# Reload of the parked GLA branch output in three column pieces into its low-part buffer, with the waits for the hi/lo split reworked

A Trainium2 kernel in raw Bass, reviewed for correctness before it was run.

## The reference

~~~python
import math
import jax, jax.numpy as jnp
from jax import lax
import numpy as np
D_MODEL = 1024
BATCH = 1
SEQ = 1024
DEPTH = 1
DEC_BATCH = 1
DEC_SEQ = 32
PAST_LEN = 256
CHUNK = 64
Q_BLOCK = 128
EPS = 1e-6
DA_HEADS = 4
DA_DK = 64
DA_DV = 2 * DA_DK
DA_QK = DA_HEADS * 2 * DA_DK
DA_WIDTH = DA_HEADS * DA_DV
GLA_HEADS = 4
GLA_DK = 64
GLA_DV = 128
GLA_KW = GLA_HEADS * GLA_DK
GLA_VW = GLA_HEADS * GLA_DV
GLA_GATE_RANK = 16
GLA_TAU = 16.0
IN_SIZES = (DA_QK, DA_QK, DA_WIDTH, DA_WIDTH, GLA_KW, GLA_KW, GLA_VW, GLA_VW, GLA_GATE_RANK, 2 * D_MODEL)
D_IN = sum(IN_SIZES)
kernel_name = "hybrid_diffattn_gla_streaming_step"
def rmsnorm(x, g):
    xf = x.astype(jnp.float32)
    y = xf * lax.rsqrt(jnp.mean(xf * xf, axis=-1, keepdims=True) + EPS)
    return (y * g.astype(jnp.float32)).astype(x.dtype)
def project(x, g_in, w_in, w_alpha_up, b_alpha):
    bsz, t, _ = x.shape
    xn = rmsnorm(x, g_in)
    h = xn @ w_in
    split_points = [int(o) for o in np.cumsum(IN_SIZES)[:-1]]
    dq, dk, dv, dg, gq, gk, gv, gg, ga, mg = jnp.split(h, split_points, axis=-1)
    dq = dq.reshape(bsz, t, DA_HEADS, 2, DA_DK)
    dk = dk.reshape(bsz, t, DA_HEADS, 2, DA_DK)
    dv = dv.reshape(bsz, t, DA_HEADS, DA_DV)
    gq = gq.reshape(bsz, t, GLA_HEADS, GLA_DK) * (GLA_DK ** -0.5)
    gk = gk.reshape(bsz, t, GLA_HEADS, GLA_DK)
    gv = gv.reshape(bsz, t, GLA_HEADS, GLA_DV)
    log_a = jax.nn.log_sigmoid((ga @ w_alpha_up + b_alpha).astype(jnp.float32)) / GLA_TAU
    log_a = log_a.reshape(bsz, t, GLA_HEADS, GLA_DK)
    return dq, dk, dv, dg, gq, gk, gv, gg, log_a, mg
def diff_lambda(lq1, lk1, lq2, lk2, lam_init):
    f32 = jnp.float32
    return (jnp.exp(jnp.sum(lq1.astype(f32) * lk1.astype(f32)))
            - jnp.exp(jnp.sum(lq2.astype(f32) * lk2.astype(f32))) + lam_init)
def diff_attend(q, k, v, lam, mask):
    s = jnp.einsum('bqhmd,bkhmd->bhmqk', q, k).astype(jnp.float32) * (DA_DK ** -0.5)
    if mask is not None:
        s = jnp.where(mask, s, -jnp.inf)
    p = jax.nn.softmax(s, axis=-1)
    a = p[:, :, 0] - lam * p[:, :, 1]
    return jnp.einsum('bhqk,bkhv->bqhv', a.astype(v.dtype), v)
def diff_attend_prompt(q, k, v, lam):
    bsz, t = q.shape[0], q.shape[1]
    nqb = t // Q_BLOCK
    qb = jnp.moveaxis(q.reshape(bsz, nqb, Q_BLOCK, DA_HEADS, 2, DA_DK), 1, 0)
    key_chunk = jnp.arange(t) // CHUNK
    def one_block(args):
        qblk, i = args
        q_chunk = (i * Q_BLOCK + jnp.arange(Q_BLOCK)) // CHUNK
        mask = key_chunk[None, :] <= q_chunk[:, None]
        return diff_attend(qblk, k, v, lam, mask)
    o = lax.map(one_block, (qb, jnp.arange(nqb)))
    return jnp.moveaxis(o, 0, 1).reshape(bsz, t, DA_HEADS, DA_DV)
def gla_chunk(S, q, k, v, log_a):
    f32 = jnp.float32
    qf, kf, vf = q.astype(f32), k.astype(f32), v.astype(f32)
    c = q.shape[1]
    b = jnp.cumsum(log_a, axis=1)
    causal = jnp.tril(jnp.ones((c, c), dtype=bool))
    rel = b[:, :, None] - b[:, None, :]
    decay = jnp.exp(jnp.where(causal[None, :, :, None, None], rel, -jnp.inf))
    att = jnp.einsum('bthk,bshk,btshk->bhts', qf, kf, decay)
    o = (jnp.einsum('bhts,bshv->bthv', att, vf)
         + jnp.einsum('bthk,bhkv->bthv', qf * jnp.exp(b), S))
    b_last = b[:, -1]
    k_dec = kf * jnp.exp(b_last[:, None] - b)
    S_new = jnp.exp(b_last)[..., None] * S + jnp.einsum('bshk,bshv->bhkv', k_dec, vf)
    return S_new, o
def gla_prompt(q, k, v, log_a):
    bsz, t = q.shape[0], q.shape[1]
    n = t // CHUNK
    def to_chunks(a):
        return jnp.moveaxis(a.reshape(bsz, n, CHUNK, *a.shape[2:]), 1, 0)
    S0 = jnp.zeros((bsz, GLA_HEADS, GLA_DK, GLA_DV), jnp.float32)
    S_fin, o = lax.scan(lambda S, xs: gla_chunk(S, *xs), S0,
                        (to_chunks(q), to_chunks(k), to_chunks(v), to_chunks(log_a)))
    return S_fin, jnp.moveaxis(o, 0, 1).reshape(bsz, t, GLA_HEADS, GLA_DV)
def merge_branches(x, oa, ob, da_gate, gla_gate, merge_logits, da_norm_g, gla_norm_g,
                   lam_init, w_branch_a, w_branch_b, w_out):
    bsz, t, _ = x.shape
    oa = rmsnorm(oa.astype(x.dtype), da_norm_g) * (1.0 - lam_init)
    oa = oa.reshape(bsz, t, DA_WIDTH) * jax.nn.silu(da_gate)
    ob = rmsnorm(ob.astype(x.dtype), gla_norm_g).reshape(bsz, t, GLA_VW) * jax.nn.silu(gla_gate)
    g_a, g_b = jnp.split(jax.nn.sigmoid(merge_logits), 2, axis=-1)
    mixed = g_a * (oa @ w_branch_a) + g_b * (ob @ w_branch_b)
    return x + mixed @ w_out
def setup_inputs(seed: int = 0) -> dict:
    key = jax.random.key(seed)
    ks = jax.random.split(key, 20)
    f32 = jnp.float32
    nrm = lambda k, shape, s: (jax.random.normal(k, shape, f32) * s)
    return {
        "x_prompt": nrm(ks[0], (BATCH, SEQ, D_MODEL), 1.0),
        "x_sample": nrm(ks[1], (DEC_BATCH, DEC_SEQ, D_MODEL), 1.0),
        "cache_k": nrm(ks[2], (DEPTH, DEC_BATCH, PAST_LEN, DA_HEADS, 2, DA_DK), 1.0),
        "cache_v": nrm(ks[3], (DEPTH, DEC_BATCH, PAST_LEN, DA_HEADS, DA_DV), 1.0),
        "state_gla": nrm(ks[4], (DEPTH, DEC_BATCH, GLA_HEADS, GLA_DK, GLA_DV), 1.0),
        "norm_in_g": 1.0 + nrm(ks[5], (DEPTH, D_MODEL), 0.02),
        "w_in": nrm(ks[6], (DEPTH, D_MODEL, D_IN), D_MODEL ** -0.5),
        "w_alpha_up": nrm(ks[7], (DEPTH, GLA_GATE_RANK, GLA_KW), GLA_GATE_RANK ** -0.5),
        "b_alpha": nrm(ks[8], (DEPTH, GLA_KW), 0.1),
        "lambda_q1": nrm(ks[9], (DEPTH, DA_DK), 0.1),
        "lambda_k1": nrm(ks[10], (DEPTH, DA_DK), 0.1),
        "lambda_q2": nrm(ks[11], (DEPTH, DA_DK), 0.1),
        "lambda_k2": nrm(ks[12], (DEPTH, DA_DK), 0.1),
        "da_norm_g": 1.0 + nrm(ks[13], (DEPTH, DA_DV), 0.02),
        "gla_norm_g": 1.0 + nrm(ks[14], (DEPTH, GLA_DV), 0.02),
        "w_branch_a": nrm(ks[15], (DEPTH, DA_WIDTH, D_MODEL), DA_WIDTH ** -0.5),
        "w_branch_b": nrm(ks[16], (DEPTH, GLA_VW, D_MODEL), GLA_VW ** -0.5),
        "w_out": nrm(ks[17], (DEPTH, D_MODEL, D_MODEL), D_MODEL ** -0.5),
        "norm_final_g": 1.0 + nrm(ks[18], (D_MODEL,), 0.02),
    }
def reference(x_prompt, x_sample, cache_k, cache_v, state_gla, norm_in_g, w_in, w_alpha_up, b_alpha,
              lambda_q1, lambda_k1, lambda_q2, lambda_k2, da_norm_g, gla_norm_g,
              w_branch_a, w_branch_b, w_out, norm_final_g):
    xp, xs = x_prompt, x_sample
    kp_all, vp_all, sp_all, ks_all, vs_all, ss_all = [], [], [], [], [], []
    for l in range(DEPTH):
        lam_init = 0.8 - 0.6 * math.exp(-0.3 * l)
        lam = diff_lambda(lambda_q1[l], lambda_k1[l], lambda_q2[l], lambda_k2[l], lam_init)
        dq, dk, dv, dg, gq, gk, gv, gg, log_a, mg = project(xp, norm_in_g[l], w_in[l], w_alpha_up[l], b_alpha[l])
        oa = diff_attend_prompt(dq, dk, dv, lam)
        s_p, ob = gla_prompt(gq, gk, gv, log_a)
        xp = merge_branches(xp, oa, ob, dg, gg, mg, da_norm_g[l], gla_norm_g[l], lam_init,
                            w_branch_a[l], w_branch_b[l], w_out[l])
        kp_all.append(dk)
        vp_all.append(dv)
        sp_all.append(s_p.astype(x_prompt.dtype))
        dq, dk, dv, dg, gq, gk, gv, gg, log_a, mg = project(xs, norm_in_g[l], w_in[l], w_alpha_up[l], b_alpha[l])
        k_full = jnp.concatenate([cache_k[l], dk], axis=1)
        v_full = jnp.concatenate([cache_v[l], dv], axis=1)
        oa = diff_attend(dq, k_full, v_full, lam, None)
        s_s, ob = gla_chunk(state_gla[l].astype(jnp.float32), gq, gk, gv, log_a)
        xs = merge_branches(xs, oa, ob, dg, gg, mg, da_norm_g[l], gla_norm_g[l], lam_init,
                            w_branch_a[l], w_branch_b[l], w_out[l])
        ks_all.append(dk)
        vs_all.append(dv)
        ss_all.append(s_s.astype(state_gla.dtype))
    y_prompt = rmsnorm(xp, norm_final_g)
    y_sample = rmsnorm(xs, norm_final_g)
    new_k_prompt = jnp.stack(kp_all)
    new_v_prompt = jnp.stack(vp_all)
    new_gla_prompt = jnp.stack(sp_all)
    new_k_sample = jnp.stack(ks_all)
    new_v_sample = jnp.stack(vs_all)
    new_gla_sample = jnp.stack(ss_all)
    return (y_prompt, y_sample, new_k_prompt, new_v_prompt, new_gla_prompt, new_k_sample, new_v_sample, new_gla_sample)
_drawn_inputs = setup_inputs
def setup_inputs(seed=0):
    import zlib
    import numpy as np
    out = dict(_drawn_inputs(seed))
    spreads = {}
    factors = {'lambda_q1': 31.112,
     'lambda_k1': 45.773,
     'lambda_k2': 31.752,
     'da_norm_g': 37.558,
     'gla_norm_g': 30.898,
     'norm_final_g': 8.416,
     'lambda_q2': 8.0}
    for name, (base, spread) in spreads.items():
        noise = np.random.default_rng([zlib.crc32(name.encode()), seed]).standard_normal(out[name].shape)
        drawn = base * np.exp(spread * noise) if base else spread * noise
        out[name] = __import__('jax').numpy.asarray(drawn.astype(out[name].dtype))
    for name, factor in factors.items():
        out[name] = (out[name] * factor).astype(out[name].dtype)
    return out
~~~

## The kernel before

This version failed with a data race:

~~~text
RaceCondition: Single-core race (core 0)
WRITE(branch_out) without proper synchronization with prior op WRITE(da_branch_lo) that updates gla_branch_loaded to 16, but this WRITE only waited on gla_branch_loaded >= 0. The prior op is SDMA packets on HWDGE queue of SP (qSPDynamicHW) engines 0,1,2,3,4,5,6,7,8,9,10,11,12,13,14,15 (#92 on engine 0).
Prior Instruction I-199 :  SP DMACopy wait:S[gla_branch_stored]>=16 out=[dt.float32@da_branch_lo_set:[[4224, 128], [1, 4224]]] in=[dt.float32@gla_branch_scratch_set:[[4224, 128], [1, 4224]]] queue=qSPDynamicHW mode=Copy oob_is_err=True cce_op=AluOpType.bypass single_packet=False ant_dge_precooked=True  update:S[gla_branch_loaded]+=16
Current Instruction I-3643 : DVE TensorScalarPtr wait:S[turn_bank0_full]>=60 out=[dt.float32@branch_out_set+512:[[4224, 128], [1, 128]]] in=[dt.float32@turn_bank0_set:[[512, 128], [1, 128]], dt.float32@branch_norm_gains_set+2:[[4, 128], [1, 1]], dt.float32@da_gate0_set+512:[[1056, 128], [1, 128]]] op0=AluOpType.mult reverse0=False op1=AluOpType.mult reverse1=False apply_transpose=False is_tensor_scalar_addr=False is_scalar_tensor_tensor=True is_tensor_tensor_scan=False negate_second_output=False  update:S[turn_bank0_free]++1
~~~

Parts that the change does not touch are left out, as marked.

~~~python
from contextlib import ExitStack
import numpy as np
import concourse.bass as bass
from concourse import mybir
D = 1024
SEQ, DEC, PAST = 1024, 32, 256
T = SEQ + DEC
P = 128
KD_ = D // P
TT = SEQ // P
NTT = TT + 1
TH = T // 3
H = 4
DK, DV = 64, 128
GDK, GDV = 64, 128
RANK = 16
EPS = 1e-6
SCALE = DK ** -0.5
LAM_INIT = 0.8 - 0.6
NLEV = 7
NCO = 3
NFI = NLEV - NCO
MIDL = 4
KC = T + PAST
O_DQ, O_DK, O_DV, O_DG = 0, 512, 1024, 1536
O_GQ, O_GK, O_GV, O_GG = 2048, 2304, 2560, 3072
O_GA, O_MG = 3584, 3600
BIG = -1e30
DRAIN = (2, 3, 3, 2)
A_SPLITS = {0: 0, 1: 1, 3: 2, 6: 3, 8: 4, 10: 5, 11: 6, 13: 7, 15: 8, 17: 9, 19: 10}
LATE = [("b", 0), ("b", 1), ("b", 2), ("b", 3), ("a", 0), ("a", 1), ("o", 0), ("o", 1), ("a", 2), ("o", 2), ("o", 3), ("o", 4),
        ("a", 3), ("o", 5), ("o", 6), ("o", 7)]
STEPS = H * NTT
COLS = {"ga": O_GA, "gk": O_GK, "gq": O_GQ, "gv": O_GV, "gg": O_GG, "mg": O_MG,
        "dq": O_DQ, "dk": O_DK, "dv": O_DV, "dg": O_DG}
X_ORDER = """sq0 ms0 xn0 sq1 ms1 sq2 ms2 xn1 xn2 gain hi0 hi1 lo0 xt0,0 xt0,1 xt0,2 xt0,3 lo1 sq3 ms3 unit0,0,0
# ... lines 37 to 39 left out
XG = [range(3 * g, 3 * g + 3) for g in range(3)]
G_KEPT = 2 * 2 * 8 * P + NTT * 2 * GDV + 2 * T + 2 * P + 2 * NFI * 64 + 2 * 3 * P + 2 * T + NTT * 2 * P + 2 * P + 2 * P + NFI * 64 + 2 * P + 4 * GDV
REST = G_KEPT - (2 * 4 * P + 3 * T + 2 * KC + (NTT + 2) * DV + 3 * SEQ + 2 * TT * P + 3 * DV)
OSC = 2.0 ** -40
OCLAMP = 2.0 ** 60
LAM_BOUND = 2.0 ** 110
OINF = 2.0 ** 48
# ... lines 47 to 71 left out
def projection_tiles():
    return [(k, i, COLS[k] + P * i) for part in phases().values() for k, i in part]
def unit_no(t, th):
    return 2 * th + t if t < 2 else 3 * t + th
def units_done(t):
    return unit_no(t, 2) + 1
def stage_list(tiles):
    at = {(k, i): t for t, (k, i, _) in enumerate(tiles)}
# ... lines 80 to 87 left out
    def unit(kind, i, th):
# ... lines 89 to 103 left out
            stages.append(("ks", i, th))
        if th == 2:
            if kind in ("gg", "dg"):
                stages.append(("silu", t))
            elif kind in ("gv", "dv", "dk"):
                later.extend(("tokens", t, q) for q in range(3))
            elif kind == "dq" and i == 0:
                stages.append(("cload", 0))
            elif kind == "mg":
                stages.append(("mgout", t))
                if t == len(tiles) - 1:
                    stages.append(("gate", 1))
                elif t == len(tiles) - 2:
                    stages.append(("gate", 0))
        if t == len(tiles) - 1:
            branch.append(("bsplit", th))
    part = {name: [(k, i, th) for k, i in v for th in range(3)] for name, v in phases().items()}
    def shares(units, weights):
        out, done = [], 0
        for n in range(len(weights)):
            upto = round(len(units) * sum(weights[:n + 1]) / sum(weights))
            out.append(units[done:upto])
            done = upto
        return out
    for what in X_ORDER.split():
        name = what.rstrip("0123456789,")
        stages.append((name,) + tuple(int(v) for v in what[len(name):].split(",") if v))
    for n, u in enumerate(part["first"][6:]):
        unit(*u)
        if n < 3:
            stages.append((("la",), ("la2",), ("la3",))[n])
# ... lines 135 to 202 left out
            stages.append(("aQ",) + two)
        if branch:
            stages.append(branch.pop(0))
    def load(s):
        return sum(w * len(key_tiles((s - n) % NTT)) for n, w in ((0, 2), (1, 1), (2, 2)))
    b_units = [("b", f, th) for f in range(KD_) for th in range(3)]
    last = len(b_units) - sum(DRAIN)
    cost = [(u, 2) for u in part["att"]] + [(u, 1) for u in b_units[:last]]
    halves = [u for u, c in cost for _ in range(c)]
    fill, seen = [], set()
    for part_ in shares(halves, [100 - load(s) for s in range(STEPS)]):
        fill.append([u for u in dict.fromkeys(part_) if u not in seen])
        seen.update(part_)
    for s in range(STEPS):
        h, i = divmod(s, NTT)
        if s == NTT:
            stages.append(("obload",))
        if i == 4 and h + 1 < H:
            stages.append(("vload", h + 1))
        more = [("asplit", s - STEPS + 2)] if s >= STEPS - 2 else []
        step(s, fill[s], more)
        assert not (s == STEPS - 3 and part["att"][-1] not in seen)
    flush()
    for n in range(3):
        units = b_units[last:last + DRAIN[n]]
        last += DRAIN[n]
        step(STEPS + n, units, [("asplit", 2), ("asplit", 3)] if n == 0 else [("asplit", 4)] if n == 1 else [])
    stages.append(("asplit", 5))
    for u in b_units[last:]:
        unit(*u)
    for v in range(3 * KD_):
        if v % 3 == 0 and v < 3 * KD_ - 6:
# ... lines 235 to 239 left out
def branch_pieces():
    return [(h, 0, T, NTT) for h in range(H - 1)] + [(H - 1, TH * th, TH * (th + 1), -(-TH * (th + 1) // P)) for th in range(3)]
def hybrid_kernel(nc, a, o):
    F = mybir.dt.float32
    R = mybir.dt.float32r
    ALU = mybir.AluOpType
    ACT = mybir.ActivationFunctionType
    AX = mybir.AxisListType
    tiles = projection_tiles()
    stages = stage_list(tiles)
    NP_ = len(tiles)
# ... lines 251 to 253 left out
    NFT = 2
# ... lines 255 to 280 left out
    tanh_dram = nc.dram_tensor("merge_tanh_scratch", (16, P, T), F, kind="Internal").ap()
    ob_dram = nc.dram_tensor("gla_branch_scratch", (P, H * T), F, kind="Internal").ap()
    ctx = ExitStack()
    with ctx:
        def sem(name):
            return ctx.enter_context(nc.semaphore(name))
        def keep(name, shape, dt=F):
            return ctx.enter_context(nc.sbuf_tensor(name, shape, dt))
# ... lines 289 to 298 left out
        FT = [keep(f"feature_stage{s}", [P, T]) for s in range(NFT)]
        inner = ExitStack()
        OAB = inner.enter_context(nc.sbuf_tensor("branch_out", [P, H, T], F))
        inner.close()
        BLA = keep("da_branch_lo", [P, H, T], R)
        stat = keep("stats", [P, 64])
        sm = keep("softmax_stats", [P, 4, 8])
        def region(build):
            inner = ExitStack()
            got = build(lambda name, shape, dt=F: inner.enter_context(nc.sbuf_tensor(name, shape, dt)))
            inner.close()
            return got
        def region_a(kind):
            inner = ExitStack()
            def al(name, shape, dt=R):
                return inner.enter_context(nc.sbuf_tensor(name, shape, dt))
# ... lines 315 to 320 left out
            return inner, got
        inner, (MB, BHB, BLB) = region_a("gla_branch")
        inner.close()
        inner, (MXH, WOH1, WOL1) = region_a("mixed")
# ... lines 325 to 329 left out
        g = region(lambda al: dict(
            E=[al(f"decays{s}", [P, 8, P]) for s in range(2)], QE=[al(f"q_decayed{s}", [P, 8, P]) for s in range(2)],
            GV=al("gla_v", [P, NTT, 2 * GDV]), GG=al("gla_gate", [P, 2, T]),
            KDT=[al(f"k_to_end{s}", [P, P]) for s in range(2)], ML=al("level_scores", [P, 2, NFI, 64]),
            KSQ=al("square_junk", [P, 2, GDV]), AT=al("gla_scores", [P, 2, P]), ON=al("gla_out", [P, 2, GDV]),
            GK=al("gla_k", [P, T]), GQ=al("gla_q", [P, T]), LA=al("log_alpha", [P, NTT, 2 * P]),
            LAH=al("log_alpha_hi", [P, P], R), LAL=al("log_alpha_lo", [P, P], R),
            GM=al("running_sums", [P, 2, P], R), MK=al("level_masks", [P, NFI, 64]), CM=al("coarse_mask", [P, P]),
            BC=al("log_decay", [P, P]),
            S=al("state", [P, 2, GDV]), SS=al("state_sample", [P, 2, GDV]),
            GA=al("gate_rank", [2 * RANK + 1, T]), WU=al("w_alpha", [2 * RANK + 1, 2 * P]),
            LW=al("log_alpha_work", [P, NTT * 2 * P])))
        def attention(al):
            low = dict(
                QD=[al(f"q_stacked{s}", [P, 4, P], R) for s in range(2)],
                GATE=[al(f"da_gate{s}", [P, T]) for s in range(2)], Q1=al("da_q1", [P, T]), K1=al("k_stacked1", [P, 2, KC], R),
                V1=al("da_v1", [P, NTT + 2, DV]),
                P0=[al(f"probs0_{s}", [P, SEQ]) for s in range(2)], P1=al("probs1", [P, SEQ]),
                AT=[al(f"probsT{s}", [P, TT, P]) for s in range(2)],
                OS=al("da_out", [P, DV]), OC=al("da_out_scaled", [P, DV]), ONA=al("da_out_normed", [P, DV]))
            al("recurrent_rest", [P, REST])
            high = dict(
                Q0=al("da_q0", [P, T]), K0=al("k_stacked0", [P, 2, KC], R), V0=al("da_v0", [P, NTT + 2, DV]),
                CK=al("cache_k_stage", [P, 2, P]), TM=al("tokens_stage", [P, NTT, P]))
            both = {**low, **high}
            return {**both, **{x: [both[x + "0"], both[x + "1"]] for x in "QKV"}}
        t_ = region(attention)
        OBS = BLA[:, :, :].bitcast(F)
        GMF = g["LW"][:, 0:2 * P].rearrange("p (l t) -> p l t", l=2)
        LW9 = g["LW"][:, :].rearrange("p (i f) -> p i f", i=NTT)
        def final_products(al):
            got = al("mixed_lo", [P, KD_, T], R), al("w_out_hi0", [P, KD_, 512], R)
            mix0 = al("mix_work0", [P, TH])
            w_lo0 = al("w_out_lo0", [P, KD_, 512], R)
            got += (al("da_branch_hi", [P, H, T], R), w_lo0)
            al("gate_place", [P, G_KEPT + 2 * P + NTT * P + T + 2 * KC + (NTT + 2) * DV - KD_ * T - 2 * KD_ * 512 - TH - H * T])
            return got + ([mix0, al("mix_work1", [P, TH])],)
        MXL, WOH0, BHA, WOL0, mixw = region(final_products)
        WOH, WOL = (WOH0, WOH1), (WOL0, WOL1)
        MXS = BHA[:, :, :].rearrange("p h t -> p (h t)")[:, 0:KD_ * 2 * DEC].rearrange("p (k b t) -> p k b t", k=KD_, b=2)
        PJ = [ctx.enter_context(nc.psum_tensor(f"proj_bank{s}", [P, 512], F)) for s in range(2)]
        SC = ctx.enter_context(nc.psum_tensor("score_banks", [P, 4, 512], F))
        TB = [ctx.enter_context(nc.psum_tensor(f"turn_bank{b}", [P, 512], F)) for b in range(2)]
# ... lines 373 to 389 left out
        s_wlo = sem("w_lo_written")
        s_unit = sem("unit_done")
        s_uout = sem("unit_out")
        s_silu = sem("silu_done")
# ... lines 394 to 418 left out
        s_sout = sem("state_stored")
        s_obst = sem("gla_branch_stored")
        s_tmst = sem("tokens_stage_stored")
        s_ckld = sem("cache_k_loaded")
# ... lines 423 to 433 left out
        s_lame = sem("lambda_exp")
        s_obld = sem("gla_branch_loaded")
        s_bh = sem("gla_branch_hi")
        s_bl = sem("gla_branch_lo")
        s_ah = sem("da_branch_hi")
# ... lines 439 to 466 left out
        LATE_POOL = NP_ + 5
        NM = NP_ + KD_
        NW = NM + KD_
# ... lines 470 to 479 left out
        def store_y(sp, i):
# ... lines 481 to 485 left out
            for e in range(2):
                sp.wait_ge(s_yo, i + 1 + e)
                c = slice(512 * e, 512 * (e + 1))
                sp.dma_start(dst[:, c], OAB_rows[i % 3][0:ntok(i), c]).then_inc(s_yst[i % 3], 16)
        def raw_ready(eng, w):
            eng.wait_ge(s_raw[w % 2], sum(32 if NP_ <= v and LATE[v - NP_][0] != "o" else 16 for v in range(w % 2, w + 1, 2)))
        GAW = w_hi[0][:, :, :].rearrange("p k n -> p (k n)")[:, 0:KD_ * 2 * RANK].rearrange("p (k b n) -> p k b n", k=KD_, b=2)
        def halves(w):
            if w == 0:
                return GAW[:, :, 0, :], GAW[:, :, 1, :]
            kind, i = LATE[w - NP_] if w >= NP_ else ("in", w)
            if kind == "o":
                c = slice(P * (i % 4), P * (i % 4 + 1))
                return WOH[i // 4][:, :, c], WOL[i // 4][:, :, c]
            slot = i % 2 if kind == "in" else (NP_ + i) % 2
            return w_hi[slot][:, :, :], w_lo[slot][:, :, :]
        def split_hi(w):
            raw_ready(act_, w)
            kind, i = LATE[w - NP_] if w >= NP_ else ("in", w)
            if kind == "in" and w >= 2 or kind == "b" and i < 2:
                act_.wait_ge(s_unit, units_done(w - 2))
            elif kind == "b":
                act_.wait_ge(s_bunit, 6 * (i - 1))
# ... lines 509 to 515 left out
            elif kind == "o" and i == 4:
                act_.wait_ge(s_bunit, 3 * KD_)
            nc.scalar.activation(halves(w)[0], raw[w % 2][:, :, 0:P if w else RANK], ACT.Copy).then_inc(s_whi, 1)
        def split_lo(w):
            dve_.wait_ge(s_whi, w + 1)
# ... lines 521 to 528 left out
        def tok(i):
            return slice(P * i, P * i + ntok(i))
        def second(ap, l, n):
            half = 64 >> l
# ... lines 533 to 541 left out
        def _(sp):
            def load_w(w):
                dst = raw[w % 2][:, :, :]
                if w >= 2:
                    sp.wait_ge(s_wlo, w - 1)
                if w < NP_:
                    c0 = tiles[w][2]
                    width = P if w else RANK
                    sp.dma_start(dst[:, :, 0:width], w_in[:, :, c0:c0 + width]).then_inc(s_raw[w % 2], 16)
                    return
                kind, i = LATE[w - NP_]
                if kind == "o":
                    sp.dma_start(dst, w_o[:, :, P * i:P * (i + 1)]).then_inc(s_raw[w % 2], 16)
# ... lines 555 to 583 left out
            for st in stages:
# ... lines 585 to 608 left out
                elif kind == "obout":
                    freed(sp, ("gT", 1, NTT - 1))
                    sp.wait_ge(s_sout, 128)
                    sp.dma_start(ob_dram, OAB[:, :, :].rearrange("p h t -> p (h t)")).then_inc(s_obst, 16)
                elif kind == "tokens" and st[2] == 2 and tiles[st[1]][0] != "gv":
                    tk, h, _ = tiles[st[1]]
                    freed(sp, st)
                    dp, ds = (nk_p, nk_s) if tk == "dk" else (nv_p, nv_s)
                    if tk == "dk":
                        dp_, ds_ = dp[0, 0, :, h, :, :].rearrange("(i p) m d -> p i (m d)", p=P), \
                            ds[0, 0, :, h, :, :].rearrange("t m d -> t (m d)")
                    else:
                        dp_, ds_ = dp[0, 0, :, h, :].rearrange("(i p) d -> p i d", p=P), ds[0, 0, :, h, :]
                    rows_ = t_["TM"] if tk == "dk" else t_["V"][h % 2]
                    sp.dma_start(dp_, rows_[:, 0:TT, :]).then_inc(s_tmst, 16)
                    sp.dma_start(ds_, rows_[0:DEC, TT, :]).then_inc(s_tmst, 16)
                elif kind == "obload":
                    sp.wait_ge(s_obst, 16)
                    sp.dma_start(OBS.rearrange("p h t -> p (h t)"), ob_dram).then_inc(s_obld, 16)
                elif kind == "gate":
                    n = st[1]
                    if n == 0:
                        sp.wait_ge(s_tmst, 32 * 2 * H)
                        for s in range(NFT):
                            sp.wait_ge(s_mgst[s], 16 * (seen[s] - (s == mg_slots[1])))
                    elif n < 3:
                        sp.wait_ge(s_mgst[mg_slots[n - 1]], 16 * seen[mg_slots[n - 1]])
                    elif n <= KD_ + 2:
                        sp.wait_ge(s_bout, 3 * (n - 2))
                    else:
                        sp.wait_ge(s_mixa, 3 * (n - KD_ - 2))
                    sp.dma_start(gates[n % 3], tanh_dram[KD_ * (1 - n // KD_) + n % KD_, :, :]).then_inc(s_tld[n % 3], 16)
                elif kind == "cload":
                    h = st[1]
# ... lines 643 to 672 left out
        def _(act):
            def keys_hi(h, cols, src, s_hi):
                for m in range(2):
                    r = slice(64 * m, 64 * m + 64)
                    last = nc.scalar.activation(t_["K"][h % 2][r, m, cols], src[r, :], ACT.Copy)
                last.then_inc(s_hi, 1)
            def square_x(i):
# ... lines 680 to 685 left out
            for st in stages:
# ... lines 687 to 691 left out
                elif kind == "xt":
                    q, k = st[1], st[2]
                    b = KD_ * q + k
                    cols = slice(P * XG[q][0], min(P * (XG[q][-1] + 1), T))
                    act.wait_ge(s_xt, b + 1)
                    if b == 0:
                        act.wait_ge(s_gain, 1)
                    nc.scalar.activation(XH[:, k, cols], SC[:, b % 4, 0:cols.stop - cols.start], ACT.Copy,
                                         scale=gain[:, k:k + 1]).then_inc(s_xh, 1)
                elif kind == "lam":
# ... lines 702 to 705 left out
                elif kind == "unit" and st[3] == 1:
                    t, th = st[1], st[2]
                    tk, i, _ = tiles[t]
                    u = unit_no(t, th)
                    cols = slice(TH * th, TH * (th + 1))
                    bank = PJ[u % 2][:, 0:TH]
                    if th == 0 and t in ft_no and ft_no[t] >= NFT:
                        old = ft_tiles[ft_no[t] - NFT]
# ... lines 714 to 728 left out
                    if th == 0 and tk == "dq" and i >= 2:
                        act.wait_ge(s_qd, NTT * (i - 1))
                    act.wait_ge(s_unit, u + 1)
                    if tk == "ga":
                        if th == 0:
                            act.wait_ge(s_gateset, 1)
                        nc.scalar.activation(g["GA"][0:2 * RANK, cols], bank[0:2 * RANK, :], ACT.Copy).then_inc(s_uout, 1)
                    elif tk == "gk":
                        nc.scalar.activation(g["GK"][:, cols], bank, ACT.Copy).then_inc(s_uout, 1)
                    elif tk == "gq":
                        nc.scalar.activation(g["GQ"][:, cols], bank, ACT.Copy, scale=GDK ** -0.5).then_inc(s_uout, 1)
                    elif tk == "dq":
                        nc.scalar.activation(t_["Q"][i % 2][:, cols], bank, ACT.Copy).then_inc(s_uout, 1)
                    elif tk in ("gg", "dg"):
                        dst = g["GG"][:, i % 2, cols] if tk == "gg" else t_["GATE"][i % 2][:, cols]
                        nc.scalar.activation(dst, bank, ACT.Tanh, scale=0.5)
                        nc.scalar.activation(FT[ft_no[t] % NFT][:, cols], bank, ACT.Copy).then_inc(s_uout, 1)
                    elif tk == "mg":
                        nc.scalar.activation(FT[ft_no[t] % NFT][:, cols], bank, ACT.Tanh, scale=0.5).then_inc(s_uout, 1)
                    else:
                        nc.scalar.activation(FT[ft_no[t] % NFT][:, cols], bank, ACT.Copy).then_inc(s_uout, 1)
                elif kind == "la":
                    LW = LW9
                    act.wait_ge(s_gconst, 96)
                    nc.scalar.activation(g["GM"][:, :, :], GMF, ACT.Copy).then_inc(s_gm, 1)
                    filled(act, st)
                    act.wait_ge(s_gm, 1)
# ... lines 756 to 758 left out
                elif kind == "la2":
                    LW = LW9
                    act.wait_ge(s_ab, 2)
                    for n, i in ((P, slice(0, TT)), (DEC, slice(TT, NTT))):
                        nc.scalar.activation(LW[0:n, i, :], LW[0:n, i, :], ACT.Exp, scale=-1.0).then_inc(s_ln, 1)
                elif kind == "la3":
                    LW = LW9
                    act.wait_ge(s_ln, 2)
                    for n, i in ((P, slice(0, TT)), (DEC, slice(TT, NTT))):
                        nc.scalar.activation(LW[0:n, i, :], LW[0:n, i, :], ACT.Ln, bias=1.0).then_inc(s_ln, 1)
                    act.wait_ge(s_laset, 1)
                    nc.scalar.activation(g["LAH"][:, :], g["LA"][:, 0, 0:P], ACT.Copy).then_inc(s_lahi, 1)
                elif kind == "tokens":
                    t, q = st[1], st[2]
# ... lines 773 to 783 left out
                    dst = g["GV"][0:r, gr[0]:gr[0] + k, GDV * (i % 2):GDV * (i % 2) + GDV] if tk == "gv" \
                        else (t_["TM"] if tk == "dk" else t_["V"][i % 2])[0:r, gr[0]:gr[0] + k, :]
                    nc.scalar.activation(dst, psum3(turn, k, P)[0:r, :, :], ACT.Copy).then_inc(free, 1)
                elif kind == "gE":
                    j, c = st[1], st[2]
                    k = NTT * j + c
                    n = ntok(c)
                    E = g["E"][k % 2]
                    filled(act, st)
                    if k:
                        act.wait_ge(s_gd, 2 * k)
                    nc.scalar.activation(g["BC"][:, 0:n], turn[:, 2 * P:2 * P + n], ACT.Copy).then_inc(s_gb, 1)
                    nc.scalar.activation(E[:, NLEV, 0:n], turn[:, 2 * P:2 * P + n], ACT.Exp).then_inc(s_gx, 1)
                    nc.scalar.activation(g["KDT"][k % 2][0:n, :], turn[0:n, 0:P], ACT.Exp).then_inc(s_kx, 1)
                    if k + 1 < 2 * NTT:
                        j2, c2 = divmod(k + 1, NTT)
                        n2 = ntok(c2)
                        nc.scalar.activation(g["LAH"][0:n2, :], g["LA"][0:n2, c2, P * j2:P * j2 + P],
                                             ACT.Copy).then_inc(s_lahi, 1)
                    for p, L in enumerate((slice(levels(n)[0], MIDL), slice(MIDL, NLEV))):
                        act.wait_ge(s_gd, 2 * k + p + 1)
                        nc.scalar.activation(E[:, L, 0:n], E[:, L, 0:n], ACT.Abs).then_inc(s_gabs, 1)
                        act.wait_ge(s_gabs, 2 * k + p + 1)
                        nc.scalar.activation(E[:, L, 0:n], E[:, L, 0:n], ACT.Exp, scale=-1.0).then_inc(s_gx, 1)
                elif kind == "gO":
                    n = ntok(st[2])
                    filled(act, st)
                    if st[1] or st[2]:
                        act.wait_ge(s_gss, 2 * (NTT * st[1] + st[2]))
                    for e in range(2):
                        nc.scalar.activation(g["KSQ"][0:n, e, :], turn[0:n, GDV * e:GDV * (e + 1)], ACT.Square,
                                             accum_out=stat[0:n, 42 + e:43 + e]).then_inc(s_gss, 1)
                elif kind == "bsplit":
                    cols = slice(TH * st[1], TH * (st[1] + 1))
                    act.wait_ge(s_unit, unit_no(NP_ - 1, st[1]) + 1)
                    act.wait_ge(s_obld, 16)
                    nc.scalar.activation(BHB[:, :, cols], OBS[:, :, cols], ACT.Copy).then_inc(s_bh, 1)
                elif kind == "asplit":
                    h, t0, t1, upto = pieces[st[1]]
                    act.wait_ge(s_bl, 3)
                    freed(act, ("aO", h, upto - 1))
                    nc.scalar.activation(BHA[:, h, t0:t1], OAB[:, h, t0:t1], ACT.Copy).then_inc(s_ah, 1)
                elif kind == "aunit":
                    f, th = st[1], st[2]
                    v = 3 * f + th
                    act.wait_ge(s_mix, v + 1)
                    nc.scalar.activation(MXH[:, f, TH * th:TH * (th + 1)], mixw[v % 2][:, :], ACT.Copy).then_inc(s_mxh, 1)
                elif kind == "cache":
                    h = st[1]
                    filled(act, st)
                    nc.scalar.activation(t_["CK"][:, :, :].rearrange("p i f -> p (i f)"), turn[:, 0:PAST], ACT.Copy).then_inc(free, 1)
                elif kind == "aS":
                    h, i = st[1], st[2]
# ... lines 837 to 853 left out
                elif kind == "qd":
# ... lines 855 to 862 left out
                    for m in range(2):
                        for e in (m, 1 - m):
                            last = nc.scalar.activation(t_["QD"][s % 2][64 * e:64 * e + 64, 2 * m, 0:n],
                                                        t_["Q"][h % 2][64 * m:64 * m + 64, tok(i)], ACT.Copy)
                    last.then_inc(s_qdh, 1)
                elif kind == "ks":
                    h, th = st[1], st[2]
                    t, cols = ft_at["dk", h], slice(TH * th, TH * (th + 1))
                    if h >= 2 and th == 0:
                        act.wait_ge(s_sc, 2 * NTT * (h - 1))
                    act.wait_ge(s_uout, unit_no(t, th) + 1)
                    keys_hi(h, cols, FT[ft_no[t] % NFT][:, cols], s_ksh)
                elif kind == "kc":
                    h = st[1]
                    freed(act, ("cache", h))
                    keys_hi(h, slice(T, KC), t_["CK"][:, :, :].rearrange("p i f -> p (i f)"), s_kch)
                elif kind == "aX":
                    h, i, q = st[1], st[2], st[3]
# ... lines 881 to 887 left out
                    for r, lo, hi in evac_parts(i, gr):
                        last = nc.scalar.activation(t_["AT"][s % 2][0:r, lo:hi, 0:n],
                                                    psum3(turn, 4, P)[0:r, lo - gr[0]:hi - gr[0], 0:n], ACT.Copy)
                    last.then_inc(free, 1)
                elif kind == "aQ":
# ... lines 893 to 897 left out
            act.wait_ge(s_mxh, 3 * KD_)
            nc.scalar.activation(MXS[:, :, 0, :], MXH[:, :, SEQ:T].bitcast(F), ACT.Copy).then_inc(s_mxs, 1)
            for i in range(NTT):
                n = ntok(i)
# ... lines 902 to 948 left out
        def _(dve):
# ... lines 950 to 965 left out
            def mixed_lo(v):
                f, th = divmod(v, 3)
                cols = slice(TH * th, TH * (th + 1))
                dve.wait_ge(s_mxh, v + 1)
                nc.vector.tensor_tensor(MXL[:, f, cols], mixw[v % 2][:, :], MXH[:, f, cols].bitcast(F),
                                        ALU.subtract).then_inc(s_mxl, 1)
            def keys_lo(h, cols, src, s_done):
                for m in range(2):
                    r, other = slice(64 * m, 64 * m + 64), slice(64 - 64 * m, P - 64 * m)
                    K = t_["K"][h % 2]
                    last = nc.vector.tensor_tensor(K[other, m, cols], src[r, :], K[r, m, cols].bitcast(F), ALU.subtract)
                last.then_inc(s_done, 1)
            for st in stages:
# ... lines 979 to 992 left out
                elif kind == "xt":
                    q, k = st[1], st[2]
                    b = KD_ * q + k
                    cols = slice(P * XG[q][0], min(P * (XG[q][-1] + 1), T))
                    dve.wait_ge(s_xh, b + 1)
                    nc.vector.scalar_tensor_tensor(out=XL[:, k, cols], in0=SC[:, b % 4, 0:cols.stop - cols.start],
# ... lines 999 to 1021 left out
                elif kind == "la":
                    LA, LW = g["LA"], LW9
# ... lines 1024 to 1028 left out
                elif kind == "la3":
                    LA, LW = g["LA"], LW9
                    freed(dve, ("la",))
                    dve.wait_ge(s_z, 1)
                    dve.wait_ge(s_ln, 4)
                    for n, i in ((DEC, slice(TT, NTT)), (P, slice(0, TT))):
                        last = nc.vector.scalar_tensor_tensor(
                            out=LA[0:n, i, :].rearrange("p i f -> p (i f)"), in0=LW[0:n, i, :].rearrange("p i f -> p (i f)"),
# ... lines 1037 to 1048 left out
                elif kind == "gE":
                    j, c = st[1], st[2]
                    k, n = NTT * j + c, ntok(c)
                    E = g["E"][k % 2]
# ... lines 1053 to 1071 left out
                elif kind == "gL":
# ... lines 1073 to 1075 left out
                    L = slice(ls[0], NFI)
                    ML, AT = g["ML"], g["AT"]
# ... lines 1078 to 1103 left out
                elif kind == "gO":
# ... lines 1105 to 1110 left out
                    S = g["S"] if c < TT else g["SS"]
                    bs = bank_of["gS", j, c]
                    for e in range(2):
                        r = slice(64 * e, 64 * e + 64)
                        up = TB[bs][r, GDV * e:GDV * (e + 1)]
                        if c == 0:
# ... lines 1117 to 1119 left out
                                                                  in1=up, op0=ALU.mult, op1=ALU.add)
                    last.then_inc(s_free[bs], 1)
                    dve.wait_ge(s_gss, 2 * (k + 1))
                    nc.vector.tensor_scalar(stat[0:n, 44:46], stat[0:n, 42:44], 1.0 / GDV, EPS,
                                            ALU.mult, ALU.add).then_inc(s_gms, 1)
                elif kind == "gT":
                    j, c = st[1], st[2]
                    n = ntok(c)
                    filled(dve, st)
                    nc.vector.scalar_tensor_tensor(out=OAB[:, 2 * j:2 * j + 2, tok(c)], in0=psum3(turn, 2, n),
                                                   scalar=norm_g[:, 3:4], in1=g["GG"][:, :, tok(c)],
                                                   op0=ALU.mult, op1=ALU.mult).then_inc(free, 1)
                elif kind == "bsplit":
                    cols = slice(TH * st[1], TH * (st[1] + 1))
                    dve.wait_ge(s_bh, st[1] + 1)
                    nc.vector.tensor_tensor(BLB[:, :, cols], OBS[:, :, cols], BHB[:, :, cols].bitcast(F),
                                            ALU.subtract).then_inc(s_bl, 1)
                elif kind == "asplit":
                    h, t0, t1, _ = pieces[st[1]]
                    dve.wait_ge(s_ah, st[1] + 1)
                    nc.vector.tensor_tensor(BLA[:, h, t0:t1], OAB[:, h, t0:t1], BHA[:, h, t0:t1].bitcast(F),
                                            ALU.subtract).then_inc(s_al, 1)
                elif kind == "bunit":
                    f, th = st[1], st[2]
                    u = 3 * f + th
                    cols = slice(TH * th, TH * (th + 1))
                    dve.wait_ge(s_bunit, u + 1)
                    dve.wait_ge(s_tld[f % 3], 16 * (f // 3 + 1))
                    nc.vector.scalar_tensor_tensor(out=MB[:, f, cols], in0=gates[f % 3][:, cols], scalar=1.0, in1=PJ[u % 2][:, 0:TH],
                                                   op0=ALU.add, op1=ALU.mult).then_inc(s_bout, 1)
                elif kind == "aunit":
                    f, th = st[1], st[2]
                    v = 3 * f + th
                    cols = slice(TH * th, TH * (th + 1))
                    dve.wait_ge(s_aunit, v + 1)
                    if v == 0:
# ... lines 1156 to 1159 left out
                    nc.vector.scalar_tensor_tensor(out=mixw[v % 2][:, :], in0=gates[(KD_ + f) % 3][:, cols], scalar=1.0,
                                                   in1=SC[:, v % 4, 0:TH], op0=ALU.add, op1=ALU.mult).then_inc(s_mixa, 1)
                    dve.wait_ge(s_mixa, v + 1)
                    dve.wait_ge(s_bout, u_last)
# ... lines 1164 to 1189 left out
                elif kind == "ks":
                    h, th = st[1], st[2]
                    cols = slice(TH * th, TH * (th + 1))
                    dve.wait_ge(s_ksh, 3 * h + th + 1)
                    keys_lo(h, cols, FT[ft_no[ft_at["dk", h]] % NFT][:, cols], s_ks)
                elif kind == "qd":
                    h, i = st[1], st[2]
                    s, n = NTT * h + i, ntok(i)
                    QD, Q = t_["QD"][s % 2], t_["Q"][h % 2]
# ... lines 1199 to 1205 left out
                    for m in range(2):
                        r = slice(64 * m, 64 * m + 64)
                        last = nc.vector.tensor_tensor(QD[r, 2 * m + 1, 0:n], Q[r, tok(i)], QD[r, 2 * m, 0:n].bitcast(F),
                                                       ALU.subtract)
                    last.then_inc(s_qd, 1)
                elif kind == "kc":
                    h = st[1]
                    dve.wait_ge(s_kch, h + 1)
                    keys_lo(h, slice(T, KC), t_["CK"][:, :, :].rearrange("p i f -> p (i f)"), s_kc)
                elif kind == "aC":
                    h, i = st[1], st[2]
# ... lines 1217 to 1245 left out
                elif kind == "aO":
# ... lines 1247 to 1249 left out
                    if h == 0 and i == 0:
                        dve.wait_ge(s_obst, 16)
                    nc.vector.scalar_tensor_tensor(out=OAB[:, h, tok(i)], in0=turn[:, 0:n], scalar=norm_g[:, 2:3],
                                                   in1=t_["GATE"][h % 2][:, tok(i)],
# ... lines 1254 to 1285 left out
        def _(pe):
# ... lines 1287 to 1290 left out
            for st in stages:
# ... lines 1292 to 1312 left out
                elif kind == "unit":
# ... lines 1314 to 1332 left out
                    if st[3] == 1:
                        last.then_inc(s_unit, 1)
                elif kind == "bunit":
                    f, th = st[1], st[2]
# ... lines 1337 to 1340 left out
                    if u < 2:
                        pe.wait_ge(s_uout, 3 * NP_)
                    else:
                        pe.wait_ge(s_bout, u - 1)
# ... lines 1345 to 1430 left out
                elif kind == "gO":
# ... lines 1432 to 1435 left out
                    S = g["S"] if c < TT else g["SS"]
# ... lines 1437 to 1470 left out
                elif kind == "aS":
# ... lines 1472 to 1481 left out
                    QD, K = t_["QD"][s % 2], t_["K"][h % 2]
# ... lines 1483 to 1525 left out
            for i in range(NTT):
                n = ntok(i)
                for e in range(2):
# ... lines 1529 to 1533 left out
                    if i == 0:
                        pe.wait_ge(s_wlo, NP_ + LATE.index(("o", 4 * e + 3)) + 1)
                    if i == TT:
                        pe.wait_ge(s_mxs, 2)
                    for k in range(KD_):
                        pe.wait_ge(s_mxl, 3 * k + 1 + min((P * i + n - 1) // TH, 2))
                        if i == TT:
                            both = MXS[:, k, :, :].rearrange("p b t -> p (b t)")
# ... lines 1542 to 1548 left out
_INS = ["x_prompt", "x_sample", "cache_k", "cache_v", "state_gla", "norm_in_g", "w_in", "w_alpha_up", "b_alpha",
        "lambda_q1", "lambda_k1", "lambda_q2", "lambda_k2", "da_norm_g", "gla_norm_g",
        "w_branch_a", "w_branch_b", "w_out", "norm_final_g"]
_OUTS = [(1, SEQ, D), (1, DEC, D), (1, 1, SEQ, H, 2, DK), (1, 1, SEQ, H, DV), (1, 1, H, GDK, GDV),
# ... lines 1553 to 1566 left out
def kernel(**inputs):
# ... lines 1568 to 1571 left out
    for name, arr in [(n, np.ascontiguousarray(inputs[n])) for n in _INS] + list(constants().items()):
        arrays[f"in_{name}"] = arr
        aps[name] = nc.dram_tensor(f"in_{name}", arr.shape, mybir.dt.from_np(arr.dtype), kind="ExternalInput").ap()
    outs = [nc.dram_tensor(f"out_{i}", s, mybir.dt.float32, kind="ExternalOutput").ap() for i, s in enumerate(_OUTS)]
# ... lines 1576 to 1579 left out
~~~

## The change

The GLA branch output is parked in DRAM so that the attention output can reuse `branch_out`, and it is read back later for the hi/lo split that feeds the b products. The reload used to land in `da_branch_lo`, which shares its bytes with `branch_out`. It now lands in `gla_branch_lo` (`BLB`), one third of the columns at a time, as soon as the last projection tile has finished with that third of the normalised input. ScalarE then rounds the third into `BHB`, and VectorE subtracts in place so that `BLB` ends up holding the low part.

~~~diff
--- before.py
+++ after.py
@@ -115,8 +115,9 @@
                     stages.append(("gate", 1))
                 elif t == len(tiles) - 2:
                     stages.append(("gate", 0))
         if t == len(tiles) - 1:
+            stages.append(("obload", th))
             branch.append(("bsplit", th))
     part = {name: [(k, i, th) for k, i in v for th in range(3)] for name, v in phases().items()}
     def shares(units, weights):
         out, done = [], 0
@@ -214,10 +215,8 @@
         fill.append([u for u in dict.fromkeys(part_) if u not in seen])
         seen.update(part_)
     for s in range(STEPS):
         h, i = divmod(s, NTT)
-        if s == NTT:
-            stages.append(("obload",))
         if i == 4 and h + 1 < H:
             stages.append(("vload", h + 1))
         more = [("asplit", s - STEPS + 2)] if s >= STEPS - 2 else []
         step(s, fill[s], more)
@@ -353,9 +352,8 @@
                 CK=al("cache_k_stage", [P, 2, P]), TM=al("tokens_stage", [P, NTT, P]))
             both = {**low, **high}
             return {**both, **{x: [both[x + "0"], both[x + "1"]] for x in "QKV"}}
         t_ = region(attention)
-        OBS = BLA[:, :, :].bitcast(F)
         GMF = g["LW"][:, 0:2 * P].rearrange("p (l t) -> p l t", l=2)
         LW9 = g["LW"][:, :].rearrange("p (i f) -> p i f", i=NTT)
         def final_products(al):
             got = al("mixed_lo", [P, KD_, T], R), al("w_out_hi0", [P, KD_, 512], R)
@@ -622,10 +620,14 @@
                     rows_ = t_["TM"] if tk == "dk" else t_["V"][h % 2]
                     sp.dma_start(dp_, rows_[:, 0:TT, :]).then_inc(s_tmst, 16)
                     sp.dma_start(ds_, rows_[0:DEC, TT, :]).then_inc(s_tmst, 16)
                 elif kind == "obload":
-                    sp.wait_ge(s_obst, 16)
-                    sp.dma_start(OBS.rearrange("p h t -> p (h t)"), ob_dram).then_inc(s_obld, 16)
+                    th = st[1]
+                    cols = slice(TH * th, TH * (th + 1))
+                    if th == 0:
+                        sp.wait_ge(s_obst, 16)
+                    sp.wait_ge(s_unit, unit_no(NP_ - 1, th) + 1)
+                    sp.dma_start(BLB[:, :, cols].bitcast(F), ob_dram.rearrange("p (h t) -> p h t", h=H)[:, :, cols]).then_inc(s_obld, 16)
                 elif kind == "gate":
                     n = st[1]
                     if n == 0:
                         sp.wait_ge(s_tmst, 32 * 2 * H)
@@ -814,11 +816,10 @@
                         nc.scalar.activation(g["KSQ"][0:n, e, :], turn[0:n, GDV * e:GDV * (e + 1)], ACT.Square,
                                              accum_out=stat[0:n, 42 + e:43 + e]).then_inc(s_gss, 1)
                 elif kind == "bsplit":
                     cols = slice(TH * st[1], TH * (st[1] + 1))
-                    act.wait_ge(s_unit, unit_no(NP_ - 1, st[1]) + 1)
-                    act.wait_ge(s_obld, 16)
-                    nc.scalar.activation(BHB[:, :, cols], OBS[:, :, cols], ACT.Copy).then_inc(s_bh, 1)
+                    act.wait_ge(s_obld, 16 * (st[1] + 1))
+                    nc.scalar.activation(BHB[:, :, cols], BLB[:, :, cols].bitcast(F), ACT.Copy).then_inc(s_bh, 1)
                 elif kind == "asplit":
                     h, t0, t1, upto = pieces[st[1]]
                     act.wait_ge(s_bl, 3)
                     freed(act, ("aO", h, upto - 1))
@@ -1131,9 +1132,9 @@
                                                    op0=ALU.mult, op1=ALU.mult).then_inc(free, 1)
                 elif kind == "bsplit":
                     cols = slice(TH * st[1], TH * (st[1] + 1))
                     dve.wait_ge(s_bh, st[1] + 1)
-                    nc.vector.tensor_tensor(BLB[:, :, cols], OBS[:, :, cols], BHB[:, :, cols].bitcast(F),
+                    nc.vector.tensor_tensor(BLB[:, :, cols], BLB[:, :, cols].bitcast(F), BHB[:, :, cols].bitcast(F),
                                             ALU.subtract).then_inc(s_bl, 1)
                 elif kind == "asplit":
                     h, t0, t1, _ = pieces[st[1]]
                     dve.wait_ge(s_ah, st[1] + 1)
~~~

## The check

The check is the build for the chip, then a run in the instruction-level simulator with its race detector on. The run must end, and the outputs must be finite and agree with the reference within bounds. The ways it can end:

A. it passes
B. a data race: two accesses to the same memory (SBUF, PSUM or DRAM) that nothing orders, a PSUM bank conflict among them
C. a semaphore race: a wait that different increments can meet, or an increment or clear that is not ordered with a wait and can change what the wait sees
D. deadlock or hang: instructions wait on each other for ever, whether the build finds the cycle, the simulator stops, or the run times out
E. NaN or inf turns up in an output or on the way
F. wrong values: finite, but they differ from the reference by more than the check allows
G. a read of memory that was never written or still holds another tile's data, or an access out of bounds
H. the build refuses the kernel: no space, an operand or instruction that the hardware rules do not allow, or a check of the builder such as low-precision accumulation
I. the chip stops the program with an error

## The review, before the run

**The old race.** `branch_out` is allocated, its stack is closed, and `da_branch_lo` is then allocated at the same place. The old reload therefore wrote over the attention output. With `OBS` gone, the reload no longer writes into those bytes. `aO` still waits for `s_obst` before its first overwrite, so the parked copy is complete. Closed.

**New home of the data.** `MB`, `BHB` and `BLB` need 8T + 4T + 4T words. This fits an overlay of the two [P, 8, T] input buffers, although the allocator lines are not shown. The old `bsplit` used the same condition per third, `unit_no(NP_ - 1, th) + 1`, and SP now takes that wait before each DMA. PE runs in order, so the last tile's unit on third `th` is the last reader of those columns. ScalarE dropped its own `s_unit` wait, but it inherits that order through SP's wait, the DMA and `s_obld`.

**Scratch in DRAM.** `obout` increments `s_obst`. SP waits for 16 before piece 0, and pieces 1 and 2 follow on SP. Safe.

**In-place split.** ScalarE reads `BLB` and writes `BHB`, then increments `s_bh`. VectorE waits `st[1] + 1` and overwrites `BLB` element for element. `asplit` already does the same with `OAB` and `BLA`. Safe.

**Shapes and dtypes.** Both DMA sides are [128, 4, 352] float32. The destination is bitcast, so there is no cast. The earlier build accepted a float32 DMA into a float32r tensor. Safe.

**Deadlock.** Each `("obload", th)` is appended after its unit stages, and the split comes later in the list. At `th == 2` the SP order is `mgout`, `gate 1`, `obload 2`. None of the visible waits needs a later stage.

**Semaphore `s_obld`: the least trusted place.** Three DMAs now add 16 each to one semaphore. ScalarE waits for partial totals, `16 * (st[1] + 1)`: 16, 32, 48. The Trainium skill's DMA page says that the 16 of a DMA that uses 16 engines is made of separate engine completions. It adds that two DMAs in flight on one semaphore can satisfy a partial wait before the first has landed. For example, 15 engines finishing pieces 0 and 1 give 30 while the last engine has finished neither. The wait for 16 has then passed with part of piece 0 stale. Being on the same queue does not help.

What could order piece n+1 after piece n lands? SP never waits on `s_obld`. It waits only on `s_unit` between pieces 0 and 1, and PE's unit needs only the evacuation of the unit two before it. An indirect path would need ScalarE to pass `bsplit` n before PE runs the next unit, or before the evacuation that `mgout` presumably waits for.

A `bsplit` is popped only at the end of a step, one per step. The fill has 36 steps. A rough estimate of 18 to 20 attention-phase tiles, which the listing does not show, gives 54 to 60 units at cost 2, plus 14 b units. That is about 3.4 to 3.7 halves per step, or nearly two units.

At least two of the last tile's three units then probably share a step. With units 0 and 1 together, pieces 0 and 1 are both open at the wait for 16. With units 1 and 2 together, pieces 1 and 2 are both open at the wait for 32.

The rest of the visible kernel avoids this pattern. `s_raw[w % 2]`, `s_tld[n % 3]`, `s_yst[i % 3]` and `s_mgst[s]` give each slot its own semaphore. `s_tmst` at `gate 0` and `s_gconst` are waited on for a full total. Only the final wait for 48 is unambiguous here. The detector's earlier message names individual SDMA engines, so it probably does not treat the queue as one FIFO.

The repair would be three semaphores, or SP waiting for the previous piece before issuing the next. The kernel could still pass if the detector orders same-queue increments, or if the units fall in three separate steps.

**Numerics.** The arithmetic is unchanged.

A 33%, B 10%, C 47%, D 4%, E 1%, F 2%, G 1%, H 2%, I 0%.

Forecast: C.

## The result

The version failed with a semaphore race.

~~~text
SemaphoreRace: Activation (I-1961) waits for semaphore $174 gla_branch_loaded >= 16, which can be met by SP (I-262) (incremented it to 16) and also by SP (I-264) (incremented it to 32): on hardware the wait may pass after either.
~~~

## The repair

A later version passed the same check. Against the failing version:

~~~diff
--- before.py
+++ after.py
@@ -424,19 +424,19 @@
         s_ex = sem("probs_written")
         s_a = sem("weights_combined")
         s_oc = sem("da_scaled")
         s_oss = sem("da_sumsq")
         s_oms = sem("da_meansq")
         s_ors = sem("da_rstd")
         s_ona = sem("da_normed")
         s_lam = sem("lambda_done")
         s_lame = sem("lambda_exp")
-        s_obld = sem("gla_branch_loaded")
+        s_obld = [sem(f"gla_branch_loaded{th}") for th in range(3)]
         s_bh = sem("gla_branch_hi")
         s_bl = sem("gla_branch_lo")
         s_ah = sem("da_branch_hi")
         s_al = sem("da_branch_lo")
         s_bunit = sem("gla_branch_product_done")
         s_bout = sem("gla_branch_product_out")
         s_tld = [sem(f"merge_tanh_loaded{s}") for s in range(3)]
         s_aunit = sem("da_branch_product_done")
         s_mixa = sem("mix_a")
@@ -620,19 +620,19 @@
                     rows_ = t_["TM"] if tk == "dk" else t_["V"][h % 2]
                     sp.dma_start(dp_, rows_[:, 0:TT, :]).then_inc(s_tmst, 16)
                     sp.dma_start(ds_, rows_[0:DEC, TT, :]).then_inc(s_tmst, 16)
                 elif kind == "obload":
                     th = st[1]
                     cols = slice(TH * th, TH * (th + 1))
                     if th == 0:
                         sp.wait_ge(s_obst, 16)
                     sp.wait_ge(s_unit, unit_no(NP_ - 1, th) + 1)
-                    sp.dma_start(BLB[:, :, cols].bitcast(F), ob_dram.rearrange("p (h t) -> p h t", h=H)[:, :, cols]).then_inc(s_obld, 16)
+                    sp.dma_start(BLB[:, :, cols].bitcast(F), ob_dram.rearrange("p (h t) -> p h t", h=H)[:, :, cols]).then_inc(s_obld[th], 16)
                 elif kind == "gate":
                     n = st[1]
                     if n == 0:
                         sp.wait_ge(s_tmst, 32 * 2 * H)
                         for s in range(NFT):
                             sp.wait_ge(s_mgst[s], 16 * (seen[s] - (s == mg_slots[1])))
                     elif n < 3:
                         sp.wait_ge(s_mgst[mg_slots[n - 1]], 16 * seen[mg_slots[n - 1]])
                     elif n <= KD_ + 2:
@@ -811,19 +811,19 @@
                     n = ntok(st[2])
                     filled(act, st)
                     if st[1] or st[2]:
                         act.wait_ge(s_gss, 2 * (NTT * st[1] + st[2]))
                     for e in range(2):
                         nc.scalar.activation(g["KSQ"][0:n, e, :], turn[0:n, GDV * e:GDV * (e + 1)], ACT.Square,
                                              accum_out=stat[0:n, 42 + e:43 + e]).then_inc(s_gss, 1)
                 elif kind == "bsplit":
                     cols = slice(TH * st[1], TH * (st[1] + 1))
-                    act.wait_ge(s_obld, 16 * (st[1] + 1))
+                    act.wait_ge(s_obld[st[1]], 16)
                     nc.scalar.activation(BHB[:, :, cols], BLB[:, :, cols].bitcast(F), ACT.Copy).then_inc(s_bh, 1)
                 elif kind == "asplit":
                     h, t0, t1, upto = pieces[st[1]]
                     act.wait_ge(s_bl, 3)
                     freed(act, ("aO", h, upto - 1))
                     nc.scalar.activation(BHA[:, h, t0:t1], OAB[:, h, t0:t1], ACT.Copy).then_inc(s_ah, 1)
                 elif kind == "aunit":
                     f, th = st[1], st[2]
                     v = 3 * f + th
~~~

## Why

**The fault.** The change turned one reload into three, all of which count on the same semaphore. Each `obload` stage ends its DMA with `.then_inc(s_obld, 16)`, for `th` = 0, 1 and 2. The `bsplit` stage on ScalarE waits for partial totals, `act.wait_ge(s_obld, 16 * (st[1] + 1))`, that is 16, 32 and 48.

The three `obload` DMAs are the only instructions in the failing version that raise `s_obld`, and they stand on SP in the order of `th`. The increment to 16 in the message, I-262, is therefore piece 0, and the increment to 32, I-264, is piece 1. The wait `gla_branch_loaded >= 16` is that of `bsplit` 0.

Before piece 1 starts, SP waits for `s_unit` to reach `unit_no(NP_ - 1, 1) + 1`. That says that PE has finished with the second third of the input. It says nothing about piece 0 having landed, or about `bsplit` 0 having passed its wait. SP never waits on `s_obld`. So both DMAs may be in flight while ScalarE waits.

A DMA's 16 is the sum of separate engine completions when it uses 16 engines. Each piece is a 128-partition tile, so by the Trainium skill's page "DMA: Bandwidth & Descriptors" each piece uses 16 engines. If 15 of them finish piece 0 and one of those also finishes piece 1, the count is 15 + 1 = 16. The wait passes while one engine's share of piece 0 is missing. This is what the message means by a wait that "may pass after either".

By the same arithmetic the wait for 32 is open to piece 2 whenever pieces 1 and 2 are both in flight. The message names only the first wait, so it does not show whether the check would also report that one. The wait for 48, the full total, is free of this ambiguity in any case.

The version before had one load and one value to wait for, so this ambiguity could not arise there. Its failure was a different one, the shared bytes of `da_branch_lo` and `branch_out`.

**The repair.** Three lines change. `s_obld = [sem(f"gla_branch_loaded{th}") for th in range(3)]` makes one semaphore per piece, the DMA ends with `.then_inc(s_obld[th], 16)`, and ScalarE waits with `act.wait_ge(s_obld[st[1]], 16)`. All three are needed together. Each semaphore now receives one DMA's increments only, so 16 can be reached only when all of that piece has landed. This cures the fault and does not merely quiet the check, because the missing order between landing and reading is now there.

**What has nothing to do with it.** The repaired version keeps the load into `BLB`, the DRAM scratch and its `s_obst` wait, SP's `s_unit` wait, the bitcasts and the in-place subtraction. It passed with them, so none of them caused the failure.

**Not settled.** Some of the lines that place units and splits into steps are left out. The message shows that piece 1's increment was not ordered after the first wait, but not whether the units of pieces 0 and 1 fell into one step. Making SP wait for the previous piece before it issues the next would also separate the counts, but it is not run.

## On a chip

Yes, it could do harm: ScalarE could read part of `BLB` before it is loaded, and VectorE's in-place subtraction could also run while that DMA is still writing, so that wrong branch values could reach the products. This rests on the skill's DMA page, which reports stale data on trn2 when two DMAs in flight share a semaphore; this kernel was not run on a chip.

## The review in hindsight

The review was right, with C at 47%. The step that decided it was the question "What could order piece n+1 after piece n lands?" and the answer read from the code: "SP never waits on `s_obld`. It waits only on `s_unit` between pieces 0 and 1". With three increments of 16 set against waits for 16, 32 and 48, that made the wait for 16 suspect; an indirect order through ScalarE and PE still had to be weighed, and for that the review used its estimate of steps and units. Comparing with `s_raw[w % 2]`, `s_tld[n % 3]` and `s_yst[i % 3]`, which have a semaphore per slot, also pointed to the repair that passed.

The estimate of steps and units leaned on lines that are left out, and the review marked it as rough. The result neither confirms nor refutes that two units shared a step. The review also saw correctly that the in-place split, the shapes and the new placement were not the trouble; the repaired version keeps all of them and passes.

## What to carry to other kernels

When one DMA is split into several, look at what each wait on its semaphore now means. A wait for a partial total of several DMAs on one semaphore does not say which of them has landed, even on one queue, unless something holds the later DMAs back until the earlier ones have landed. Check that each piece in flight has its own semaphore, or that each wait is for the total of all the DMAs that can have been issued on it by then, or that something holds the later DMAs back until the earlier ones have landed.
